# A change to a kernel

A Trainium2 kernel in Tile. Each change is traced through the code before it is run; then its result is given, and at the end why.

## The inputs

From the reference program:

~~~python
D_MODEL = 1024
BATCH = 1
SEQ = 256
DEPTH = 2
N_HEADS = 8
KV_HEADS = 2
GROUP = N_HEADS // KV_HEADS
HEAD_DIM = 64
Q_DIM = N_HEADS * HEAD_DIM
KV_DIM = KV_HEADS * HEAD_DIM
WINDOW = 128
BLOCK = 128
NUM_BUCKETS = 32
MAX_DISTANCE = 128
CONV_DIM = 512
CONV_WIDTH = 31
N_BRANCHES = 2
GATE_DIM = N_BRANCHES * D_MODEL
IN_DIM = Q_DIM + 2 * KV_DIM + 2 * CONV_DIM + GATE_DIM
D_FF = 2816
PLE_DIM = 256
NEG_INF = -1e9
kernel_name = "hybrid_gated_swa_conformer_encoder"
_drawn_inputs = setup_inputs
def setup_inputs(seed: int = 0) -> dict:
    key = jax.random.key(seed)
    ks = jax.random.split(key, 26)
    f32 = jnp.float32
    def w(k, shape, fan_in):
        return jax.random.normal(k, shape, f32) * (fan_in ** -0.5)
    def gain(k, shape):
        return 1.0 + 0.02 * jax.random.normal(k, shape, f32)
    L, D = DEPTH, D_MODEL
    return {
        "x": jax.random.normal(ks[0], (BATCH, SEQ, D), f32),
        "p": jax.random.normal(ks[1], (DEPTH, BATCH, SEQ, PLE_DIM), f32),
        "rel_bias": 0.1 * jax.random.normal(ks[2], (NUM_BUCKETS, N_HEADS), f32),
        "norm_ffn1": gain(ks[3], (L, D)),
        "w_ffn1_in": w(ks[4], (L, D, 2 * D_FF), D),
        "w_ffn1_out": w(ks[5], (L, D_FF, D), D_FF),
        "norm_mix": gain(ks[6], (L, D)),
        "w_in": w(ks[7], (L, D, IN_DIM), D),
        "q_norm": gain(ks[8], (L, HEAD_DIM)),
        "k_norm": gain(ks[9], (L, HEAD_DIM)),
        "sink": 0.5 * jax.random.normal(ks[10], (L, N_HEADS), f32),
        "conv_w": w(ks[11], (L, CONV_WIDTH, CONV_DIM), CONV_WIDTH),
        "conv_b": 0.02 * jax.random.normal(ks[12], (L, CONV_DIM), f32),
        "conv_ln_g": gain(ks[13], (L, CONV_DIM)),
        "conv_ln_b": 0.02 * jax.random.normal(ks[14], (L, CONV_DIM), f32),
        "w_attn_out": w(ks[15], (L, Q_DIM, D), Q_DIM),
        "w_conv_out": w(ks[16], (L, CONV_DIM, D), CONV_DIM),
        "w_o": w(ks[17], (L, D, D), D),
        "norm_ffn2": gain(ks[18], (L, D)),
        "w_ffn2_in": w(ks[19], (L, D, 2 * D_FF), D),
        "w_ffn2_out": w(ks[20], (L, D_FF, D), D_FF),
        "norm_pe": gain(ks[21], (L, D)),
        "w_pe_gate": w(ks[22], (L, D, D), D),
        "w_pe_proj": w(ks[23], (L, PLE_DIM, D), PLE_DIM),
    }
def setup_inputs(seed=0):
    import zlib
    import numpy as np
    out = dict(_drawn_inputs(seed))
    spreads = {}
    factors = {'rel_bias': 8.0,
     'norm_ffn1': 5.686,
     'norm_mix': 6.101,
     'q_norm': 8.0,
     'k_norm': 8.0,
     'sink': 8.0,
     'conv_b': 14.215,
     'conv_ln_g': 18.909,
     'conv_ln_b': 24.563,
     'norm_ffn2': 6.232,
     'norm_pe': 64.0}
    for name, (base, spread) in spreads.items():
        noise = np.random.default_rng([zlib.crc32(name.encode()), seed]).standard_normal(out[name].shape)
        drawn = base * np.exp(spread * noise) if base else spread * noise
        out[name] = __import__('jax').numpy.asarray(drawn.astype(out[name].dtype))
    for name, factor in factors.items():
        out[name] = (out[name] * factor).astype(out[name].dtype)
    return out
~~~

## The kernel

This version passes the check below. Parts that the changes do not touch are left out, as marked.

~~~python
import math
from contextlib import ExitStack
import concourse.bass as bass
import concourse.tile as tile
from concourse import mybir
from concourse.masks import make_identity
from concourse._compat import with_exitstack
F32 = mybir.dt.float32
F32R = mybir.dt.float32r
AF = mybir.ActivationFunctionType
ALU = mybir.AluOpType
AX = mybir.AxisListType
P = 128
T = 256
D = 1024
KD = D // P
L = 2
FF = 2816
KF = FF // P
HD = 64
QD = 512
CD = 512
KC = CD // P
TAPS = 31
PAD = TAPS // 2
GROUP = 4
NH = 8
PLE = 256
NREL = 512
# ... lines 30 to 35 stand in the diff
        self.nc, self.raw_pool, self.w_pool = nc, raw_pool, w_pool
        self.units, self.specs = [], []
        self.raw, self.ready, self.held, self.hooks = {}, {}, {}, []
        self.next_load = self.next_prep = self.next_get = 0
    def unit(self, k, n, sources):
        self.units.append((k, n, sources))
        return len(self.units) - 1
    def spec(self, k, n, pieces):
        self.specs.append((k, n, pieces, False))
    def raw_spec(self, unit, k, c0, n):
        self.specs.append((k, n, [(unit, 0, c0, 0, n)], True))
# ... lines 47 to 49 left out
    def load_upto(self, u):
        while self.next_load <= min(u, self.limit(), len(self.units) - 1):
# ... lines 52 to 54 left out
            for place, src in sources:
                self.nc.sync.dma_start(place(v), src)
            self.raw[self.next_load] = v
            self.next_load += 1
    def prep_upto(self, i):
        nc = self.nc
        while self.next_prep <= min(i, len(self.specs) - 1):
            k, n, pieces, as_is = self.specs[self.next_prep]
            for u, *_ in pieces:
                self.load_upto(u + RAW_BUFS - 2)
                if u >= self.next_load:
                    return
            if as_is:
                ((u, k0, s0, _, w),) = pieces
                self.ready[self.next_prep] = self.raw[u][:, k0 : k0 + k, s0 : s0 + w]
                self.next_prep += 1
                continue
            hi = self.w_pool.tile([P, KD * P], F32R, name="w_hi")
            lo = self.w_pool.tile([P, KD * P], F32R, name="w_lo")
            hv = hi[:, : k * n].rearrange("p (k n) -> p k n", n=n)
            lv = lo[:, : k * n].rearrange("p (k n) -> p k n", n=n)
            for u, k0, s0, d0, w in pieces:
                src = self.raw[u][:, k0 : k0 + k, s0 : s0 + w]
                nc.scalar.copy(out=hv[:, :, d0 : d0 + w], in_=src)
                nc.vector.tensor_tensor(
                    out=lv[:, :, d0 : d0 + w],
                    in0=src,
                    in1=hv[:, :, d0 : d0 + w].bitcast(F32),
                    op=ALU.subtract,
                )
            self.ready[self.next_prep] = (hv, lv)
            self.next_prep += 1
    def later(self, n, fn):
        self.hooks.append((self.next_get + n - 1, fn))
    def finish(self):
        for _, fn in self.hooks:
            fn()
        self.hooks = []
    def get(self):
        i = self.next_get
        due = [fn for at, fn in self.hooks if at <= i]
        self.hooks = [h for h in self.hooks if h[0] > i]
        for fn in due:
            fn()
        self.prep_upto(i + LOOK)
        self.next_get += 1
        return self.ready.pop(i)
@with_exitstack
def encoder_kernel(ctx: ExitStack, tc: tile.TileContext, a: dict, out: bass.AP):
    nc = tc.nc
    PS = bass.MemoryType.PSUM
    const = ctx.enter_context(tc.tile_pool(name="const", bufs=1))
    raw_pool = ctx.enter_context(tc.tile_pool(name="raw_pool", bufs=RAW_BUFS))
    w_pool = ctx.enter_context(tc.tile_pool(name="w_pool", bufs=W_BUFS))
    xp = ctx.enter_context(tc.tile_pool(name="xp", bufs=1))
    tmp = ctx.enter_context(tc.tile_pool(name="tmp", bufs=2))
    dram = ctx.enter_context(tc.tile_pool(name="dram", bufs=1, space=bass.MemoryType.DRAM))
    mmp = ctx.enter_context(tc.tile_pool(name="mmp", bufs=4, space=PS))
    atp = ctx.enter_context(tc.tile_pool(name="atp", bufs=2, space=PS))
    def mm_tile(name):
        return mmp.tile([P, 512], F32, name=name, tag="mm")
    def at_tile(name):
        return atp.tile([P, 1024], F32, name=name, tag="at")
    ident = const.tile([P, P], F32, name="ident")
    make_identity(nc, ident)
    x_ld = raw_pool.tile([P, 2, D], F32, name="x_ld", tag="raw")
    xv = a["x"][0].rearrange("(t p) d -> p t d", p=P)
    for i in range(4):
        s = slice(i * 256, (i + 1) * 256)
# ... lines 124 to 139 stand in the diff
        for name in rows:
            n = 1 if name in ("q_norm", "k_norm") else a[name].shape[1] // P
            col[name] = (c0 + r0, n)
            r0 += L * n
        ps = mm_tile("ps_par")
        nc.tensor.transpose(ps[:, :r0], tile_[:r0, :], ident[:r0, :r0])
# ... lines 146 to 152 stand in the diff
    def cols_unit(w, k, c0, n):
        return ws.unit(k, n, [(whole, w[: k * P, c0 : c0 + n].rearrange("(k p) n -> p k n", p=P))])
    def ffn_specs(w_in, w_out, quick=False):
        for j in range(KF // 2):
            if quick and j == 0:
                for c in range(2):
                    for c0 in (0, FF):
                        u = cols_unit(w_in, KD, c0 + c * P, P)
                        ws.spec(KD, P, [(u, 0, 0, 0, P)])
# ... lines 162 to 164 left out
            for c in range(2):
                ws.spec(KD, P, [(ug, 0, c * P, 0, P)])
                ws.spec(KD, P, [(uu, 0, c * P, 0, P)])
        for f in range(KD // 2):
            us = [
                ws.unit(n, 256, [(whole, w_out[k0 * P : (k0 + n) * P, f * 256 : (f + 1) * 256].rearrange("(k p) n -> p k n", p=P))])
                for k0, n in KGROUPS
            ]
            for c in range(2):
                for u, (_, n) in zip(us, KGROUPS):
                    ws.spec(n, P, [(u, 0, c * P, 0, P)])
    KGROUPS = [(0, 8), (8, 7), (15, 7)]
# ... lines 177 to 188 stand in the diff
        uq0 = cols_unit(w, KD, 0, 256)
# ... lines 190 to 195 stand in the diff
            for c in range(2):
                ws.spec(KD, P, [(u, 0, c * P, 0, P)])
        w = a["w_attn_out"][l]
        for j in range(2):
            src = w[:, j * 512 : (j + 1) * 512].rearrange("(v c p) n -> v p c n", v=2, p=HD)
            u = ws.unit(KC, 512, [
                (lambda v: v[0:HD], src[0]),
                (lambda v: v[HD : 2 * HD], src[1]),
            ])
            for c in range(2):
                ws.raw_spec(u, KC, c * 256, 256)
        w = a["w_conv_out"][l]
        for j in range(2):
            u = cols_unit(w, KC, j * 512, 512)
            for c in range(2):
                ws.raw_spec(u, KC, c * 256, 256)
        w = a["w_o"][l]
        for j in range(4):
            u = cols_unit(w, KD, j * 256, 256)
            for c in range(2):
                ws.spec(KD, P, [(u, 0, c * P, 0, P)])
# ... lines 217 to 235 left out
    for h in range(2):
        nc.gpsimd.memset(head_sel[h * HD : (h + 1) * HD, h : h + 1], 1.0 / HD)
# ... lines 238 to 241 left out
    def pcol(name, l, k):
        c0, n = col[name]
        return par[:, c0 + l * n + k : c0 + l * n + k + 1]
    def mm3(ps, w, x, first=True, last=True, k0=0, x_k0=0, n_k=None, cols=slice(0, P)):
        (wh, wl), (xh, xl) = w, x
        n_k = wh.shape[1] if n_k is None else n_k
        for k in range(n_k):
            kx = x_k0 + k
            f, e = first and k == 0, last and k == n_k - 1
# ... lines 251 to 256 stand in the diff
            xp.tile([P, KD, T], F32R, name=name + "h", tag=tag + "h"),
            xp.tile([P, KD, T], F32R, name=name + "l", tag=tag + "l"),
# ... lines 259 to 265 stand in the diff
            fn()
            if i == 0:
                flush()
        pending.append(evac)
    def rsqrt_of(ps, eps, name, **kw):
        sd = tmp.tile([P, T], F32, name="sd", bufs=1)
        nc.scalar.activation(out=sd, in_=ps, func=AF.Sqrt, bias=eps)
        r = tmp.tile([P, T], F32, name=name, **kw)
        nc.vector.reciprocal(out=r, in_=sd)
        return r
    def newton(r, v, n):
        t = tmp.tile([P, n], F32, name="nwt", tag=f"nwt{n}")
        nc.vector.tensor_tensor(out=t, in0=r, in1=r, op=ALU.mult)
# ... lines 279 to 284 stand in the diff
        def add(self, src):
            if self.acc is None:
                self.acc = tmp.tile([P, T], F32, name="sq_acc")
                nc.scalar.activation(out=self.acc, in_=src, func=AF.Square)
                return
            sq = tmp.tile([P, T], F32, name="sq")
# ... lines 291 to 296 stand in the diff
            ps = mm_tile("ps_stat")
            nc.tensor.matmul(ps[:, :T], ones_d, self.acc, start=True, stop=True)
            if tokens:
                for t in range(2):
                    nc.tensor.matmul(
# ... lines 302 to 307 stand in the diff
                sd = tmp.tile([P, 4], F32, name="sd_tok")
                nc.scalar.activation(out=sd, in_=m, func=AF.Sqrt, bias=eps6)
                self.r_tok = tmp.tile([P, 4], F32, name="r_tok")
                nc.vector.reciprocal(out=self.r_tok, in_=sd)
                self.eps_tok = tmp.tile([P, 4], F32, name="eps_tok")
                nc.vector.tensor_scalar(
                    out=self.eps_tok, in0=m, scalar1=1e-6, scalar2=1e-6, op0=ALU.add, op1=ALU.mult
                )
    def emit_x(k, gain, xn, stat):
        src = x32[:, k, :]
        nc.scalar.activation(out=xn[0][:, k, :], in_=src, func=AF.Copy, scale=gain)
        nc.vector.scalar_tensor_tensor(
            out=xn[1][:, k, :], in0=src, scalar=gain, in1=xn[0][:, k, :].bitcast(F32),
            op0=ALU.mult, op1=ALU.subtract,
        )
        stat.add(src)
    def bcast(r, n):
        return r.unsqueeze(1).broadcast_to([P, n, T])
    def split(dst, src, c=None):
# ... lines 327 to 367 stand in the diff
        rows, cw_ld, onehot, rb = late.pop("ld")
        place_params(rows, rows_late, n_par)
        cw = const.tile([P, L, TAPS, KC], F32, name="cw")
        for l in range(L):
            ps = mm_tile("ps_cw")
            nc.tensor.transpose(ps[:, : TAPS * KC], cw_ld[:, l, :], ident[: TAPS * KC, : TAPS * KC])
            nc.scalar.copy(out=cw[:, l].rearrange("p t c -> p (t c)"), in_=ps[:, : TAPS * KC])
        late["cw"] = cw
        kg = const.tile([P, L], F32, name="kg")
        cq, ck = col["q_norm"][0], col["k_norm"][0]
        nc.vector.scalar_tensor_tensor(
            out=kg, in0=par[:, cq : cq + L], scalar=HD ** -0.5, in1=par[:, ck : ck + L], op0=ALU.mult, op1=ALU.mult
        )
        late["kg"] = kg
        ps = mm_tile("ps_rb")
        nc.tensor.matmul(ps[:NH, :], rb, onehot, start=True, stop=True)
# ... lines 384 to 390 left out
        nc.scalar.dma_start(bias, skew)
        late["bias"] = bias
    def ffn(hp, l, x_in, stat_in, gain_name, xn, stat, hooks):
        h = (
            hp.tile([P, KF, T], F32R, name="h_hi"),
# ... lines 396 to 413 stand in the diff
                nc.vector.scalar_tensor_tensor(
                    out=x32[:, f, :], in0=ps[:, :T], scalar=0.5, in1=x32[:, f, :], op0=ALU.mult, op1=ALU.add
                )
                emit_x(f, pcol(gain_name, l, f), xn, stat)
            group(
                [
                    lambda i=i, k0=k0: mm3(ps[:, :T], ws.get(), h, first=i == 0, last=i == 2, x_k0=k0)
                    for i, (k0, n) in enumerate(KGROUPS)
                ],
                evac,
# ... lines 424 to 430 left out
        flush()
    def mix(l, u, st, xn, stat):
        cw, kg, bias, sink = (late[n] for n in ("cw", "kg", "bias", "sink"))
        with tc.tile_pool(name="mix_pool", bufs=1) as mp:
            cpad = mp.tile([P, KC, T + 2 * PAD], F32, name="cpad")
# ... lines 436 to 445 stand in the diff
                if t == 0:
                    nc.vector.tensor_scalar(
                        out=y[:, i, :], in0=src, scalar1=w, scalar2=pcol("conv_b", l, i), op0=ALU.mult, op1=ALU.add
                    )
                else:
                    nc.vector.scalar_tensor_tensor(
# ... lines 452 to 471 stand in the diff
            def keys_values():
                ps = at_tile("ps_kv").rearrange("p (t n) -> p t n", t=2)
                def half(i):
                    wh, wl = ws.get()
                    for t in range(2):
                        ts = slice(t * P, (t + 1) * P)
                        for k in range(KC):
                            kx = i * KC + k
# ... lines 480 to 483 left out
                def evac():
                    ms = tmp.tile([P, 4], F32, name="ms_k")
                    for t in range(2):
                        for h in range(2):
                            junk = tmp.tile([P, HD], F32, name="junk")
                            nc.scalar.activation(
                                out=junk, in_=ps[:, t, h * HD : (h + 1) * HD], func=AF.Square, scale=HD ** -0.5,
                                accum_out=ms[:, 2 * t + h : 2 * t + h + 1],
                            )
                        nc.scalar.activation(
                            out=vt[:, t, :], in_=ps[:, t, P : 2 * P], func=AF.Copy,
                            scale=st.r_tok[:, 2 * t : 2 * t + 1],
                        )
                    rk = tmp.tile([P, 4], F32, name="rk")
                    for t in range(2):
                        nc.scalar.activation(
                            out=rk[:, 2 * t : 2 * t + 2], in_=ms[:, 2 * t : 2 * t + 2], func=AF.Sqrt,
                            bias=st.eps_tok[:, 2 * t : 2 * t + 1],
                        )
                    nc.vector.reciprocal(out=rk, in_=rk)
                    vk = tmp.tile([P, 4], F32, name="vk")
                    for t in range(2):
                        nc.vector.tensor_scalar(out=vk[:, 2*t:2*t+2], in0=ms[:, 2*t:2*t+2], scalar1=st.eps_tok[:, 2 * t : 2 * t + 1], scalar2=None, op0=ALU.add)
                    newton(rk, vk, 4)
                    for t in range(2):
                        for h in range(2):
                            s = slice(h * HD, (h + 1) * HD)
                            nc.scalar.activation(
# ... lines 512 to 518 stand in the diff
                        nc.tensor.transpose(pt[:, t * P : (t + 1) * P], kn[:, t, :], ident)
# ... lines 520 to 526 stand in the diff
                ps = mm_tile("ps_q")
                def evac():
                    nc.scalar.copy(out=qT[:, c, :], in_=ps[:, :T])
                    nc.scalar.activation(out=sqq[:, c, :], in_=ps[:, :T], func=AF.Square)
# ... lines 531 to 537 stand in the diff
                for t in range(2):
                    for c in range(GROUP):
                        i = (t * GROUP + c) * 2
                        nc.tensor.matmul(
                            ps[:, i : i + 2], sqq[:, c, t * P : (t + 1) * P], head_sel, start=True, stop=True
                        )
                for t in range(2):
                    s = slice(8 * t, 8 * t + 8)
                    nc.scalar.activation(
                        out=rq[:, s], in_=ps[:, s], func=AF.Sqrt, bias=st.eps_tok[:, 2 * t : 2 * t + 1]
                    )
                nc.vector.reciprocal(out=rq, in_=rq)
                vq = tmp.tile([P, 16], F32, name="vq")
                for t in range(2):
                    s = slice(8 * t, 8 * t + 8)
                    nc.vector.tensor_scalar(out=vq[:, s], in0=ps[:, s], scalar1=st.eps_tok[:, 2 * t : 2 * t + 1], scalar2=None, op0=ALU.add)
# ... lines 554 to 557 left out
            def scores(qb, v):
                ps = at_tile("ps_s").rearrange("p (c k) -> p c k", c=GROUP)
                s = mp.tile([P, GROUP, T], F32, name="s", tag="s", bufs=2)
                for c in range(GROUP):
                    nc.tensor.matmul(
                        ps[:, c, :],
                        qT[v * HD : (v + 1) * HD, c, qb * P : (qb + 1) * P],
                        kT[v * HD : (v + 1) * HD, :],
                        start=True, stop=True,
                    )
                off = P - qb * P
                nm = tmp.tile([P, GROUP], F32, name="nm")
                for c in range(GROUP):
                    i = (qb * GROUP + c) * 2 + v
                    hd = l * NH + v * GROUP + c
                    nc.scalar.activation(out=s[:, c, :], in_=ps[:, c, :], func=AF.Copy, scale=rq[:, i : i + 1])
                    nc.vector.tensor_tensor_reduce(
                        out=s[:, c, :], in0=s[:, c, :], in1=bias[:, v * GROUP + c, off : off + T],
                        scale=1.0, scalar=sink[:, hd : hd + 1], op0=ALU.add, op1=ALU.max,
                        accum_out=nm[:, c : c + 1],
                    )
                nc.vector.tensor_scalar(out=nm, in0=nm, scalar1=-1.0, scalar2=None, op0=ALU.mult)
                den = tmp.tile([P, GROUP], F32, name="den")
                for c in range(GROUP):
                    nc.scalar.activation(
                        out=s[:, c, :], in_=s[:, c, :], func=AF.Exp, bias=nm[:, c : c + 1],
                        accum_out=den[:, c : c + 1],
                    )
                hs = slice(l * NH + v * GROUP, l * NH + (v + 1) * GROUP)
                es = tmp.tile([P, GROUP], F32, name="es")
                nc.vector.tensor_tensor(out=es, in0=nm, in1=sink[:, hs], op=ALU.add)
                nc.scalar.activation(out=es, in_=es, func=AF.Exp)
# ... lines 590 to 596 stand in the diff
                ps = at_tile("ps_pt").rearrange("p (b c q) -> p b c q", b=2, c=GROUP)
                for b in range(2):
                    for c in range(GROUP):
                        nc.tensor.transpose(ps[:, b, c, :], s[:, c, b * P : (b + 1) * P], ident)
                pT = mp.tile([P, 2, GROUP * P], F32, name="pTs", tag="pTs", bufs=2)
                nc.scalar.copy(out=pT, in_=ps.rearrange("p b c q -> p b (c q)"))
                sc[qb, v] = pT
            def gather(qb, v):
                pT = sc.pop((qb, v))
                if v == 0:
                    o_ps[qb] = mm_tile("ps_o")
                for b in range(2):
                    nc.tensor.matmul(
                        o_ps[qb][v * HD : (v + 1) * HD, :],
                        vt[:, b, v * HD : (v + 1) * HD], pT[:, b, :],
                        start=b == 0, stop=b == 1,
                    )
# ... lines 614 to 627 stand in the diff
                def evac():
                    nc.vector.tensor_tensor(out=g[:, i, :], in0=ps[:, :T], in1=st.r, op=ALU.mult)
# ... lines 630 to 641 stand in the diff
            def products(ps, x):
                w = ws.get()
                for c in range(2):
                    for k in range(KC):
                        nc.tensor.matmul(
                            ps[:, c * T : (c + 1) * T], w[:, k, c * P : (c + 1) * P], x[:, k, :],
                            start=k == 0, stop=k == KC - 1,
                        )
            def attn_out(f):
                ps = mm_tile("ps_ao")
                def evac():
                    gs = g[:, f : f + 2, :]
                    nc.vector.tensor_tensor(out=gs, in0=ps.rearrange("p (c t) -> p c t", c=2), in1=gs, op=ALU.mult)
                group([lambda: products(ps, o)], evac)
            def ln_mean():
                ps = mm_tile("ps_mu")
                for i in range(KC):
                    nc.tensor.matmul(ps[:, :T], ones_c, y[:, i, :], start=i == 0, stop=i == KC - 1)
                for i in range(0, KC, 2):
                    nc.vector.tensor_tensor(
                        out=y[:, i : i + 2, :], in0=y[:, i : i + 2, :], in1=bcast(ps[:, :T], 2), op=ALU.subtract
                    )
                    nc.scalar.activation(out=sqq[:, i : i + 2, :], in_=y[:, i : i + 2, :], func=AF.Square)
            def ln_scale():
                ps = mm_tile("ps_var")
                for i in range(KC):
                    nc.tensor.matmul(ps[:, :T], ones_c, sqq[:, i, :], start=i == 0, stop=i == KC - 1)
                rs = rsqrt_of(ps[:, :T], eps5, "rs", bufs=1)
                for i in range(KC):
                    nc.vector.tensor_tensor(out=y[:, i, :], in0=y[:, i, :], in1=rs, op=ALU.mult)
                    nc.scalar.activation(
# ... lines 673 to 685 stand in the diff
                    mp.tile([P, KC, T], F32R, name=f"ym_h{i}", tag="s", bufs=2),
                    mp.tile([P, KC, T], F32R, name=f"ym_l{i}", tag="pTs", bufs=2),
                )
                for i in range(2)
            ]
            def conv_out(f):
                ps = mm_tile("ps_co")
                def evac():
                    gs = g[:, KD + f : KD + f + 2, :]
                    nc.vector.tensor_tensor(out=gs, in0=ps.rearrange("p (c t) -> p c t", c=2), in1=gs, op=ALU.mult)
                    nc.vector.tensor_tensor(out=gs, in0=gs, in1=g[:, f : f + 2, :], op=ALU.add)
                    yh, yl = ym[f // KC]
                    split((yh[:, f % KC : f % KC + 2, :], yl[:, f % KC : f % KC + 2, :]), gs)
                group([lambda: products(ps, y)], evac)
# ... lines 700 to 702 left out
            def mix_out(f):
                ps = mm_tile("ps_wo")
                def evac():
                    nc.vector.tensor_tensor(out=x32[:, f, :], in0=ps[:, :T], in1=x32[:, f, :], op=ALU.add)
                    emit_x(f, pcol("norm_ffn2", l, f), xn, stat)
                def both():
                    w = ws.get()
                    for i in range(2):
                        mm3(ps[:, :T], w, ym[i], first=i == 0, last=i == 1, k0=i * KC, n_k=KC)
                group([both], evac)
            for f in range(KD):
                mix_out(f)
            flush()
# ... lines 716 to 721 stand in the diff
                sg = tmp.tile([P, T], F32, name="sg")
# ... lines 723 to 749 stand in the diff
            ws.finish()
# ... lines 751 to 757 stand in the diff
        pT = (hp.tile([P, 2, T], F32R, name="pT_h"), hp.tile([P, 2, T], F32R, name="pT_l"))
        ps = mm_tile("ps_pt")
        for e in range(2):
            for t in range(2):
                nc.tensor.transpose(
                    ps[:, e * T + t * P : e * T + (t + 1) * P], p_ld[:, t, e * P : (e + 1) * P], ident
# ... lines 764 to 766 left out
    st = r_cur
    for l in range(L):
        with tc.tile_pool(name="ffn1_pool", bufs=1) as hp:
            hooks = {1: lambda: late_loads(hp), 5: lambda: late_tables(hp)} if l == 0 else {}
            xn, stat = new_x("xa", f"xm{l}"), Stat()
            ffn(hp, l, x_cur, st, "norm_mix", xn, stat, hooks)
        x_cur, st = xn, stat.finish(2, tokens=True)
        xn, stat = new_x("xa", f"xf{l}"), Stat()
        mix(l, x_cur, st, xn, stat)
        x_cur, st = xn, stat.finish(2)
        with tc.tile_pool(name="ffn2_pool", bufs=1) as hp:
            xe = (hp.tile([P, KD, T], F32R, name="xe_h"), hp.tile([P, KD, T], F32R, name="xe_l"))
            stat = Stat()
            ffn(hp, l, x_cur, st, "norm_pe", xe, stat, {0: lambda: embed_load(l, hp), 4: lambda: embed_input(hp)})
            x_cur, st = xe, stat.finish(4)
            xn, stat = (new_x("xa", f"xn{l}") if l + 1 < L else None), Stat()
            embed(l, x_cur, st, xn, stat)
            x_cur, st = xn, stat.finish(2)
# ... lines 785 to 794 left out
_INS = [
    "x", "p", "rel_bias", "norm_ffn1", "w_ffn1_in", "w_ffn1_out", "norm_mix", "w_in", "q_norm", "k_norm",
    "sink", "conv_w", "conv_b", "conv_ln_g", "conv_ln_b", "w_attn_out", "w_conv_out", "w_o",
    "norm_ffn2", "w_ffn2_in", "w_ffn2_out", "norm_pe", "w_pe_gate", "w_pe_proj",
]
def kernel(**inputs):
# ... lines 801 to 803 left out
    nc = bacc.Bacc("TRN2", target_bir_lowering=False, num_devices=1)
    arrays, args = {}, {}
    for name in _INS + ["onehot"]:
        v = rel_onehot() if name == "onehot" else np.ascontiguousarray(inputs[name])
# ... lines 808 to 814 stand in the diff
~~~

## The check

Each version is built for the chip and then run in the instruction-level simulator with its race detector on. The run must end, and the outputs must be finite and agree with the reference within bounds. A version can fail by a data race, a semaphore race, a deadlock, NaN or inf, wrong values, a read of memory that it has not written, or a refusal by the build. The simulator fills memory that was never written with NaN and refuses most reads of bytes that still belong to an earlier tile. Tile gives a tile its slot at its first write; tiles of one tag take their slots in the order in which the code first writes them, while other ready work may be reordered; a deadlock over slots is found when the kernel is built.

## Change 1, to the kernel above

~~~diff
--- before.py
+++ after.py
@@ -30,6 +30,7 @@
 NEG = -1e9
 LOOK = 5
 RAW_BUFS = 4
+BACKGROUND = 1000
 W_BUFS = 6
 class Weights:
     def __init__(self, nc, raw_pool, w_pool):
@@ -124,16 +125,16 @@
         nc.sync.dma_start(x_ld[:, :, s], xv[:, :, s])
     col = {}
     par = const.tile([P, 96], F32, name="par")
-    def load_params(tile_, rows):
+    def load_params(tile_, rows, load):
         r0 = 0
         for name in rows:
             if name in ("q_norm", "k_norm"):
                 for hf in range(2):
-                    nc.scalar.dma_start(tile_[r0 : r0 + L, hf * HD : (hf + 1) * HD], a[name])
+                    load(tile_[r0 : r0 + L, hf * HD : (hf + 1) * HD], a[name])
                 r0 += L
                 continue
             n = a[name].shape[1] // P
-            nc.scalar.dma_start(tile_[r0 : r0 + L * n, :], a[name].rearrange("l (k p) -> (l k) p", p=P))
+            load(tile_[r0 : r0 + L * n, :], a[name].rearrange("l (k p) -> (l k) p", p=P))
             r0 += L * n
     def place_params(tile_, rows, c0):
         r0 = 0
@@ -146,7 +147,7 @@
         nc.scalar.copy(out=par[:, c0 : c0 + r0], in_=ps[:, :r0])
         return c0 + r0
     rows_first = const.tile([L * KD, P], F32, name="rows_first")
-    load_params(rows_first, ("norm_ffn1",))
+    load_params(rows_first, ("norm_ffn1",), nc.scalar.dma_start)
     ws = Weights(nc, raw_pool, w_pool)
     def whole(v):
         return v
@@ -177,12 +178,13 @@
     def mix_specs(l):
         w = a["w_in"][l]
         c0 = QD + 2 * P
-        for j in range(2):
+        def conv_specs(j):
             uv = cols_unit(w, KD, c0 + j * 256, 256)
             ug = cols_unit(w, KD, c0 + CD + j * 256, 256)
             for c in range(2):
                 ws.spec(KD, P, [(uv, 0, c * P, 0, P)])
                 ws.spec(KD, P, [(ug, 0, c * P, 0, P)])
+        conv_specs(0)
         ukv = cols_unit(w, KD, QD, 256)
         for i in range(2):
             ws.spec(KC, 256, [(ukv, i * KC, 0, 0, 256)])
@@ -190,6 +192,7 @@
         uq1 = cols_unit(w, KD, 256, 256)
         for c in range(GROUP):
             ws.spec(KD, P, [(uq0, 0, c * HD, 0, HD), (uq1, 0, c * HD, HD, HD)])
+        conv_specs(1)
         g0 = QD + 2 * P + 2 * CD
         for j in range(8):
             u = cols_unit(w, KD, g0 + j * 256, 256)
@@ -251,6 +254,20 @@
             nc.tensor.matmul(ps, wh[:, k0 + k, cols], xh[:, kx, :], start=f, stop=False)
             nc.tensor.matmul(ps, wh[:, k0 + k, cols], xl[:, kx, :], start=False, stop=False)
             nc.tensor.matmul(ps, wl[:, k0 + k, cols], xh[:, kx, :], start=False, stop=e)
+    def pair(name, x, fresh):
+        if not fresh:
+            ps = mm_tile(name).rearrange("p (c t) -> p c t", c=2)
+            return ps, [lambda c=c: mm3(ps[:, c, :], ws.get(), x) for c in range(2)]
+        ps = at_tile(name).rearrange("p (c t) -> p c t", c=2)[:, :, :T]
+        w = []
+        def start(c):
+            w.append(ws.get())
+            mm3(ps[:, c, :], w[c], x, last=False, n_k=KD - 1)
+        def end():
+            start(1)
+            for c in range(2):
+                mm3(ps[:, c, :], w[c], x, first=False, k0=KD - 1, x_k0=KD - 1, n_k=1)
+        return ps, [lambda: start(0), end]
     x32 = xp.tile([P, KD, T], F32, name="x32", tag="x32")
     def new_x(tag, name):
         return (
@@ -259,7 +276,7 @@
         )
     pending = []
     def flush():
-        while pending:
+        while pending and gate.ready:
             pending.pop(0)()
     def group(products, evac):
         for i, fn in enumerate(products):
@@ -279,6 +296,8 @@
         nc.vector.tensor_tensor(out=t, in0=t, in1=v, op=ALU.mult)
         nc.vector.tensor_scalar(out=t, in0=t, scalar1=-0.5, scalar2=1.5, op0=ALU.mult, op1=ALU.add)
         nc.vector.tensor_tensor(out=r, in0=r, in1=t, op=ALU.mult)
+    class gate:
+        ready = True
     class Stat:
         def __init__(self):
             self.acc = None
@@ -291,6 +310,7 @@
             nc.scalar.activation(out=sq, in_=src, func=AF.Square)
             nc.gpsimd.tensor_tensor(out=self.acc, in0=self.acc, in1=sq, op=ALU.add)
         def finish(self, after, tokens=False):
+            gate.ready = False
             ws.later(after, lambda: self.done(tokens))
             return self
         def done(self, tokens):
@@ -302,6 +322,7 @@
                         ps[:, T + 2 * t : T + 2 * t + 2], self.acc[:, t * P : (t + 1) * P], ones_d[:, 0:2],
                         start=True, stop=True,
                     )
+            gate.ready = True
             self.r = rsqrt_of(ps[:, :T], eps6, "r_x")
             if tokens:
                 m = ps[:, T : T + 4]
@@ -327,41 +348,44 @@
         hi, lo = dst
         nc.scalar.copy(out=hi, in_=src)
         nc.vector.tensor_tensor(out=lo, in0=src, in1=hi.bitcast(F32), op=ALU.subtract)
-    n_par = place_params(rows_first, ("norm_ffn1",), 0)
     x_cur = new_x("xa", "x0")
     stat = Stat()
     halves = [at_tile(f"ps_xt{i}").rearrange("p (k t) -> p k t", t=T) for i in range(2)]
-    for k in range(KD):
-        ps = halves[k // 4][:, k % 4, :]
-        for t in range(2):
-            nc.tensor.transpose(ps[:, t * P : (t + 1) * P], x_ld[:, t, k * P : (k + 1) * P], ident)
-        gain = pcol("norm_ffn1", 0, k)
-        nc.scalar.activation(out=x_cur[0][:, k, :], in_=ps, func=AF.Copy, scale=gain)
-        nc.vector.scalar_tensor_tensor(
-            out=x_cur[1][:, k, :], in0=ps, scalar=gain, in1=x_cur[0][:, k, :].bitcast(F32),
-            op0=ALU.mult, op1=ALU.subtract,
-        )
-    ws.prep_upto(1)
-    for i in range(2):
-        nc.vector.tensor_copy(x32[:, 4 * i : 4 * i + 4, :], halves[i])
-        for k in range(4 * i, 4 * i + 4):
-            stat.add(x32[:, k, :])
-    r_cur = stat.finish(3)
+    with tc.manual_schedule():
+        n_par = place_params(rows_first, ("norm_ffn1",), 0)
+        for k in range(KD):
+            ps = halves[k // 4][:, k % 4, :]
+            for t in range(2):
+                nc.tensor.transpose(ps[:, t * P : (t + 1) * P], x_ld[:, t, k * P : (k + 1) * P], ident)
+            gain = pcol("norm_ffn1", 0, k)
+            nc.scalar.activation(out=x_cur[0][:, k, :], in_=ps, func=AF.Copy, scale=gain)
+            nc.vector.scalar_tensor_tensor(
+                out=x_cur[1][:, k, :], in0=ps, scalar=gain, in1=x_cur[0][:, k, :].bitcast(F32),
+                op0=ALU.mult, op1=ALU.subtract,
+            )
+        ws.prep_upto(1)
+        for k in range(KD):
+            stat.add(halves[k // 4][:, k % 4, :])
+        for i in range(2):
+            nc.vector.tensor_copy(x32[:, 4 * i : 4 * i + 4, :], halves[i])
+    r_cur = stat.finish(5)
     late = {}
     rows_late = ("norm_mix", "norm_ffn2", "norm_pe", "conv_b", "conv_ln_g", "conv_ln_b", "q_norm", "k_norm")
     def late_loads(hp):
+        def load(dst, src):
+            tc.keep_in_program_order(nc.sync.dma_start(dst, src))
         rows = hp.tile([80, P], F32, name="rows_late")
-        load_params(rows, rows_late)
+        load_params(rows, rows_late, load)
         cw_ld = hp.tile([TAPS * KC, L, P], F32, name="cw_ld")
         for l in range(L):
-            nc.scalar.dma_start(cw_ld[:, l, :], a["conv_w"][l].rearrange("t (c p) -> (t c) p", p=P))
+            load(cw_ld[:, l, :], a["conv_w"][l].rearrange("t (c p) -> (t c) p", p=P))
         onehot = hp.tile([33, NREL], F32, name="onehot")
-        nc.scalar.dma_start(onehot, a["onehot"])
+        load(onehot, a["onehot"])
         rb = const.tile([33, NH], F32, name="rb")
         nc.gpsimd.memset(rb[32:33, :], NEG)
-        nc.scalar.dma_start(rb[0:32, :], a["rel_bias"])
+        load(rb[0:32, :], a["rel_bias"])
         sink = const.tile([P, L * NH], F32, name="sink")
-        nc.scalar.dma_start(sink, a["sink"].rearrange("l h -> (l h)").partition_broadcast(P))
+        load(sink, a["sink"].rearrange("l h -> (l h)").partition_broadcast(P))
         late["sink"] = sink
         late["ld"] = rows, cw_ld, onehot, rb
     def late_tables(hp):
@@ -396,18 +420,18 @@
             hp.tile([P, KF, T], F32R, name="h_lo"),
         )
         def gate_up(j):
-            ps = mm_tile("ps_gu")
+            ps, products = pair("ps_gu", x_in, j == 0)
             def evac():
                 gu = tmp.tile([P, 2, T], F32, name="gu")
                 nc.vector.tensor_tensor(
-                    out=gu, in0=ps.rearrange("p (c t) -> p c t", c=2), in1=bcast(stat_in.r, 2), op=ALU.mult
+                    out=gu, in0=ps, in1=bcast(stat_in.r, 2), op=ALU.mult
                 )
                 sg = tmp.tile([P, T], F32, name="sg")
                 nc.scalar.activation(out=sg, in_=gu[:, 0, :], func=AF.Silu)
                 hh = tmp.tile([P, T], F32, name="hh")
                 nc.vector.tensor_tensor(out=hh, in0=sg, in1=gu[:, 1, :], op=ALU.mult)
                 split((h[0][:, j, :], h[1][:, j, :]), hh)
-            group([lambda c=c: mm3(ps[:, c * T : (c + 1) * T], ws.get(), x_in) for c in range(2)], evac)
+            group(products, evac)
         def down(f):
             ps = mm_tile("ps_fo")
             def evac():
@@ -436,10 +460,6 @@
             nc.gpsimd.memset(cpad[:, :, 0:PAD], 0.0)
             nc.gpsimd.memset(cpad[:, :, PAD + T :], 0.0)
             y = mp.tile([P, KC, T], F32, name="y")
-            bg = []
-            def run_bg(n):
-                for _ in range(min(n, len(bg))):
-                    bg.pop(0)()
             def tap(i, t):
                 src = cpad[:, i, t : t + T]
                 w = cw[:, l, t, i : i + 1]
@@ -452,20 +472,23 @@
                         out=y[:, i, :], in0=src, scalar=w, in1=y[:, i, :], op0=ALU.mult, op1=ALU.add
                     )
             def conv_in(i):
-                ps = mm_tile("ps_c")
+                ps, products = pair("ps_c", u, i == 0)
                 def evac():
                     cc = tmp.tile([P, 2, T], F32, name="gu")
                     nc.vector.tensor_tensor(
-                        out=cc, in0=ps.rearrange("p (c t) -> p c t", c=2), in1=bcast(st.r, 2), op=ALU.mult
+                        out=cc, in0=ps, in1=bcast(st.r, 2), op=ALU.mult
                     )
                     sg = tmp.tile([P, T], F32, name="sg")
                     nc.scalar.activation(out=sg, in_=cc[:, 1, :], func=AF.Sigmoid)
                     nc.vector.tensor_tensor(out=cpad[:, i, PAD : PAD + T], in0=sg, in1=cc[:, 0, :], op=ALU.mult)
-                    bg.extend([(lambda i=i, t=t: tap(i, t)) for t in range(TAPS)])
-                group([lambda c=c: mm3(ps[:, c * T : (c + 1) * T], ws.get(), u) for c in range(2)], evac)
-            for i in range(KC):
-                conv_in(i)
-                run_bg(5)
+                    p0 = tc.cur_priority
+                    tc.cur_priority = p0 + BACKGROUND
+                    for t in range(TAPS):
+                        tap(i, t)
+                    tc.cur_priority = p0
+                group(products, evac)
+            conv_in(0)
+            conv_in(1)
             vt = mp.tile([P, 2, P], F32, name="vt")
             kn = mp.tile([P, 2, P], F32, name="kn")
             kT = mp.tile([P, T], F32, name="kT")
@@ -512,7 +535,7 @@
                                 out=kn[:, t, s], in_=ps[:, t, s], func=AF.Copy,
                                 scale=rk[:, 2 * t + h : 2 * t + h + 1],
                             )
-                    ws.later(3, turn)
+                    ws.later(5, turn)
                 def turn():
                     pt = mm_tile("ps_kt")
                     for t in range(2):
@@ -520,7 +543,6 @@
                     nc.scalar.activation(out=kT, in_=pt[:, :T], func=AF.Copy, scale=kg[:, l : l + 1])
                 group([lambda i=i: half(i) for i in range(2)], evac)
             keys_values()
-            run_bg(8)
             qT = mp.tile([P, GROUP, T], F32, name="qT")
             sqq = mp.tile([P, GROUP, T], F32, name="sqq", tag="sqq")
             def queries(c):
@@ -531,7 +553,6 @@
                 group([lambda: mm3(ps[:, :T], ws.get(), u)], evac)
             for c in range(GROUP):
                 queries(c)
-                run_bg(5)
             rq = mp.tile([P, 16], F32, name="rq")
             def query_norms():
                 ps = mm_tile("ps_rq")
@@ -590,7 +611,9 @@
                 nc.vector.tensor_tensor(out=den, in0=den, in1=es, op=ALU.add)
                 nc.vector.reciprocal(out=den, in_=den)
                 for c in range(GROUP):
-                    nc.scalar.activation(out=s[:, c, :], in_=s[:, c, :], func=AF.Copy, scale=den[:, c : c + 1])
+                    nc.vector.tensor_scalar(
+                        out=s[:, c, :], in0=s[:, c, :], scalar1=den[:, c : c + 1], scalar2=None, op0=ALU.mult
+                    )
                 sc[qb, v] = s
             def attend(qb, v):
                 s = sc.pop((qb, v))
@@ -614,14 +637,16 @@
                 if v == 1:
                     ov = o_ps.pop(qb).rearrange("p (c q) -> p c q", c=GROUP)
                     nc.scalar.copy(out=o[:, :, qb * P : (qb + 1) * P], in_=ov)
-            sched = {
-                1: [query_norms],
-                2: [lambda: scores(0, 0)], 4: [lambda: scores(0, 1)],
-                5: [lambda: attend(0, 0)], 6: [lambda: gather(0, 0), lambda: scores(1, 0)],
-                7: [lambda: attend(0, 1)], 8: [lambda: gather(0, 1), lambda: scores(1, 1)],
-                9: [lambda: attend(1, 0)], 10: [lambda: gather(1, 0)],
-                11: [lambda: attend(1, 1)], 12: [lambda: gather(1, 1)],
-            }
+            for at, fn in (
+                (2, query_norms), (4, lambda: scores(0, 0)), (7, lambda: scores(0, 1)),
+                (8, lambda: attend(0, 0)), (9, lambda: gather(0, 0)), (10, lambda: scores(1, 0)),
+                (11, lambda: attend(0, 1)), (12, lambda: gather(0, 1)), (13, lambda: scores(1, 1)),
+                (14, lambda: attend(1, 0)), (15, lambda: gather(1, 0)),
+                (17, lambda: attend(1, 1)), (18, lambda: gather(1, 1)),
+            ):
+                ws.later(at, fn)
+            conv_in(2)
+            conv_in(3)
             g = mp.tile([P, 2 * KD, T], F32, name="g")
             def gates(i):
                 ps = mm_tile("ps_g")
@@ -630,12 +655,9 @@
                 group([lambda: mm3(ps[:, :T], ws.get(), u)], evac)
             def squash(i):
                 gs = g[:, i : i + 4, :]
-                nc.scalar.activation(out=gs, in_=gs, func=AF.Sigmoid)
+                tc.keep_in_program_order(nc.scalar.activation(out=gs, in_=gs, func=AF.Sigmoid))
             for i in range(2 * KD):
-                for fn in sched.get(i, []):
-                    fn()
                 gates(i)
-                run_bg(4)
                 if i == 13:
                     for k in (0, 4, 8):
                         squash(k)
@@ -673,13 +695,12 @@
                         out=y[:, i, :], in_=y[:, i, :], func=AF.Silu,
                         scale=pcol("conv_ln_g", l, i), bias=pcol("conv_ln_b", l, i),
                     )
-            run_bg(1000)
-            attn_out(0)
             squash(12)
             ln_mean()
+            attn_out(0)
             attn_out(2)
+            ln_scale()
             attn_out(4)
-            ln_scale()
             attn_out(6)
             ym = [
                 (
@@ -716,6 +737,11 @@
     def embed(l, x_in, st, xn, stat):
         pw = [ws.get(), ws.get()]
         pl = late["pT"]
+        pe = [None, None]
+        def project(i):
+            pe[i] = at_tile("ps_pp").rearrange("p (f t) -> p f t", t=T)
+            for f in range(4):
+                mm3(pe[i][:, f, :], pw[i], pl, cols=slice(f * P, (f + 1) * P))
         def one(f):
             ps = mm_tile("ps_pe")
             def evac():
@@ -723,27 +749,24 @@
                 nc.vector.tensor_tensor(out=sg, in0=ps[:, :T], in1=st.r, op=ALU.mult)
                 nc.scalar.activation(out=sg, in_=sg, func=AF.Sigmoid)
                 hh = tmp.tile([P, T], F32, name="hh")
-                nc.vector.tensor_tensor(out=hh, in0=ps[:, T:], in1=sg, op=ALU.mult)
+                nc.vector.tensor_tensor(out=hh, in0=pe[f // 4][:, f % 4, :], in1=sg, op=ALU.mult)
                 nc.vector.tensor_tensor(out=x32[:, f, :], in0=hh, in1=x32[:, f, :], op=ALU.add)
                 if xn is not None:
                     emit_x(f, pcol("norm_ffn1", l + 1, f), xn, stat)
                 elif f < KD - 1:
                     ws.later(2, lambda: put(f))
-            group(
-                [
-                    lambda: mm3(ps[:, :T], ws.get(), x_in),
-                    lambda: mm3(ps[:, T:], pw[f // 4], pl, cols=slice((f % 4) * P, (f % 4 + 1) * P)),
-                ],
-                evac,
-            )
+            group([lambda: mm3(ps[:, :T], ws.get(), x_in)], evac)
         def put(f):
-            po = at_tile("ps_out")
+            po = mm_tile("ps_out")
             for t in range(2):
                 nc.tensor.transpose(po[:, t * P : (t + 1) * P], x32[:, f, t * P : (t + 1) * P], ident)
-            ot = tmp.tile([P, 2, P], F32, name="ot", tag="hh")
+            ot = tmp.tile([P, 2, P], F32, name="ot", bufs=3)
             nc.scalar.copy(out=ot, in_=po[:, :T].rearrange("p (t q) -> p t q", t=2))
             nc.sync.dma_start(out[0].rearrange("(t p) d -> p t d", p=P)[:, :, f * P : (f + 1) * P], ot)
+        project(0)
         for f in range(KD):
+            if f == 3:
+                project(1)
             one(f)
         flush()
         if xn is None:
@@ -751,7 +774,7 @@
             put(KD - 1)
     def embed_load(l, hp):
         p_ld = hp.tile([P, 2, PLE], F32, name="p_ld")
-        nc.scalar.dma_start(p_ld, a["p"][l, 0].rearrange("(t p) e -> p t e", p=P))
+        tc.keep_in_program_order(nc.sync.dma_start(p_ld, a["p"][l, 0].rearrange("(t p) e -> p t e", p=P)))
         late["p_ld"] = p_ld
     def embed_input(hp):
         p_ld = late.pop("p_ld")
@@ -808,7 +831,7 @@
         arrays[f"in_{name}_dram"] = v
         args[name] = nc.dram_tensor(f"in_{name}_dram", v.shape, mybir.dt.from_np(v.dtype), kind="ExternalInput").ap()
     out = nc.dram_tensor("out_0_dram", (1, T, D), F32, kind="ExternalOutput").ap()
-    with tile.TileContext(nc, schedule_with_timeline_sim=True) as tc:
+    with tile.TileContext(nc) as tc:
         encoder_kernel(tc, args, out)
     r = run(nc, [arrays], core_ids=[0])
     return r.results[0]["out_0_dram"]
~~~

### Trace

1. The diff in order, by what it touches.
   - `BACKGROUND = 1000` is a priority offset.
   - `load_params` takes a `load` callable.
   - `mix_specs` moves the second conv half behind the queries.
   - `pair` puts a fresh product in an `at` tile (two banks) with the last k-chunk deferred.
   - `flush` is gated by `gate.ready`; `Stat.finish` clears the gate and `done` sets it.
   - The prologue goes under `tc.manual_schedule()`. `stat.add` reads PSUM, and `finish(5)` replaces `finish(3)`.
   - Late loads move to sync.
   - `gate_up` and `conv_in` use `pair`; taps are emitted directly in `evac`.
   - `turn` is delayed to 5. The probability scaling moves to vector.
   - `sched` becomes `ws.later` hooks.
   - `squash(12)` and `ln_mean()` move before `attn_out(0)`, and `ln_scale` before `attn_out(4)`.
   - `embed` projects into `at` tiles; `put` uses an mm tile and tag `ot` with 3 buffers.
   - `p_ld` moves to sync, and the TileContext argument is dropped.

2. `mix_specs` against the gets. New spec order: 4 conv, 2 kv, 4 query, 4 conv, 16 gates. New get order: `conv_in(0)`, `conv_in(1)` (4), `keys_values` (2), `queries` (4), `conv_in(2)`, `conv_in(3)` (4), `gates` (16). They agree. Raw units run uv0, ug0, ukv, uq0, uq1, uv1, ug1. Preparing uq1 loads to uq1+2, whose slot held ukv, and both ukv specs were prepared earlier.

3. `pair` when fresh. Does the second open group clear the bits of the first? The tile is [P, 1024] fp32 viewed as c=2 by 512, so c=0 is one 2 KiB bank and c=1 the next. The Trainium skill's PSUM page confines a `first_mm` clear to the output's bank, so both groups survive. Chunks 0..6 run with `n_k=KD - 1`, then `k0=KD - 1, x_k0=KD - 1, n_k=1` gives chunk 7 with stop set. All eight chunks are covered.

4. Weight slots under `pair`. `start(1)` calls `get()` for i+1, which prepares i+6 in the slot of w[0] (6 buffers). w[0] is still read by chunk 7, traced later. Is that a cycle? The chunk-7 matmul needs w[0] and x chunk 7, neither of which needs tile i+6. Other ready work may be reordered, so the copy waits and no cycle forms.

5. The gate at the start. `finish(5)` registers at 4. Gets 0 and 1 belong to group 0, gets 2 and 3 to group 1. Get 4 runs `done`, then the matmuls, then `flush` drains both evacuations with `stat.r` set. Mm tiles at that point are ps_gu for j=1, ps_stat and ps_gu for j=2, within 4 buffers. For `finish(2)`, `done` fires in `start(1)`, before the next group flushes. For `finish(4)` in `embed`, gets are pw, pw, one(0), one(1); `done` fires in one(1), whose flush then runs evac 0. No flush is skipped at a pool's end, because the gate is ready by then.

6. Prologue. `stat.add(halves[...])` squares PSUM on scalar into SBUF. The gpsimd add reads `self.acc` and `sq`, both SBUF, so gpsimd touches no PSUM. x_ld's raw slot is wanted by unit 3, after transposes already traced.

7. Hooks in `mix`. Let G be the get index after `queries`. The kv `evac` runs in `queries(0)`, with next_get = G-3, so `turn` fires at G+1. `query_norms` (2) also fires at G+1; the last query evac was flushed during get G. `scores(0, 0)` is at G+3, after kT and rq exist. Middle: `attend(0, 0)` G+7, `gather(0, 0)` G+8, `scores(1, 0)` G+9, so a third `s` tile comes after the first one's last read. Last: `gather(1, 1)` G+17, while `gates(15)` takes get G+19. Every hook fires before o is used.

8. `g` and `squash`. The write is `nc.vector.tensor_tensor(out=g[:, i, :], in0=ps[:, :T], in1=st.r, op=ALU.mult)` in a deferred `evac`. `group` runs the product, flushes when `i == 0`, and then does `pending.append(evac)`. So each `evac` runs one group later:
   - `gates(0)`: nothing of g is written on return.
   - `gates(13)`: its flush wrote g[12]; `squash` of 0, 4, 8 reads g[0..11], all written.
   - `gates(15)`: its flush writes g[14]; on return `pending` holds the evac of g[15].

9. What runs next? The loop ends, then comes `squash(12)`, reading `g[:, 12:16, :]`. Before the change, `attn_out(0)` stood in front, and its `group` flushed g[15]. Could a left-out line flush instead? The old hunk ends at line 641 with `squash(k)`. Lines 642 to 672 (`products`, `attn_out`, `ln_mean`, `ln_scale`) are printed, all of them definitions, and the hunk resumes at 673. Nothing there calls `flush`. `pending` is a plain Python list, so the scheduler cannot see the undrawn write.

10. Consequence. The Sigmoid reads 256 columns of g[15] that no instruction traced before it writes. `g` is a mix_pool tile opened after ffn1_pool closed, so those bytes are either another tile's leftovers or never written. The real write to g[15] is traced afterwards in `attn_out(0)`'s flush, so the dependency is write-after-read and the read always comes first. The value written then also never passes through Sigmoid before `conv_out(6)` uses g[KD+7].

11. `ln_mean` moved: it reads y through ones_c. All taps are traced in `evac`s; that of `conv_in(3)` is flushed in `gates(0)`. This closes, and `sqq`'s query readers are earlier too.

12. `embed`: `project(1)` is traced at f=3, and evac 4 runs in `one(5)`, after pe[1] exists. Two `at` slots suffice, and `put` now uses an mm slot.

13. Space. Const tiles visible or implied by slices come to about 15,936 bytes, raw 32,768, w 49,152, xp 24,576, tmp with `ot` 20,864 and the ffn2 pool 67,584. The sum is 210,880 against about 212,800. It fits on the printed lines, though some allocations are left out.

14. Weighing. The added context methods (`manual_schedule`, `keep_in_program_order`, `cur_priority`) cannot be checked from the printed lines and carry no finding. The read of g[15] by `squash(12)` is certain on every schedule, in layer 0 already. It is a read of unwritten or stale bytes, met before any output comparison. The forecast is that kind of failure.

Verdict before the run: it reads memory that it has not written, or goes out of bounds (chance of passing: 4 in 100).

### Result

The version read memory that it had not written, or went out of bounds.

~~~text
RuntimeError: Attempt to read data for sbuf tensor g_3087 (id: 373) accessed memory that's potentially conflicting with
  - onehot_285 (line 382, id: 54)
  - tb_580 (line 408, id: 93)
~~~

## Trying a fix

Steps 8 to 10 found it: `g_3087` is read by `squash(12)` with g[15] unwritten, so its bytes still count as those of `onehot_285` and `tb_580`. A repair must drain `pending` first; `flush()` does so and keeps `ln_mean()` ahead of `attn_out(0)`.

~~~diff
--- before.py
+++ after.py
@@ -696,4 +696,5 @@
                         scale=pcol("conv_ln_g", l, i), bias=pcol("conv_ln_b", l, i),
                     )
+            flush()
             squash(12)
             ln_mean()
~~~

At the new `flush()` the gate has long been ready, so g[15] is written before the Sigmoid reads it. The earlier squashes read only g[0..11], and y and o are complete there. No tile is added and one `ps_g` is released earlier. The build already went through; what remains is a fault later in the run, in the moved `embed` products or the second layer, which the first one hid. Chance of passing: 86 in 100.

The patched version passed the check.

The run confirms that draining `pending` before `squash(12)` ends the refused read; the patched version was not run on a chip. The patch cures the fault: the multiply that writes `g[15]` now comes before its Sigmoid. It gives up only the last gate's one-group deferral, behind the product of `attn_out(0)`, and keeps `ln_mean()` in front of that group. Placing `squash(12)` behind `attn_out(0)` would mend it too.

## Why change 1 failed

The deciding rule comes from the check: the simulator refuses most reads of bytes that still belong to an earlier tile. A deferred `evac` has no instruction until a flush calls it, so Tile has nothing to order the Sigmoid behind. Before the change, the flush inside `attn_out(0)` stood between `gates(15)` and `squash(12)`.

A chip would be harmed too (not run). By the code, stale bytes are squashed, the late write replaces them, and `conv_out(6)` multiplies by a `g[15]` that never passed through Sigmoid.

The trace in hindsight. Steps 8 to 10 decided it, and they hold: step 8 for the one-group lag, step 9 for the missing flush, step 10 for the bytes that no traced instruction had written.

Step 13 rests partly on left-out allocations, and step 2 on an unprinted `limit`. Step 14 left the scheduling methods of the context open. The patched version keeps them and passes, so the build accepts them, and the gate, the `pair` weights and the space hold.

To carry over. When a call that reads a whole slice is moved across a group in code that defers each evacuation to the next group's flush, write down which evacuations are still pending at the new place. The last one has no instruction yet, so Tile cannot order the read after it.
